# A change to a kernel

A Trainium2 kernel in raw Bass. Each change is traced through the code before it is run; then its result is given, and at the end why.

## The inputs

From the reference program:

~~~python
D_MODEL = 1024
BATCH = 1
SEQ = 256
DEPTH = 2
N_A_LAYERS = DEPTH // 2
N_B_LAYERS = DEPTH - N_A_LAYERS
A_CHUNK = 128
A_GROUPS = 8
A_WIDTH = 2 * D_MODEL
A_GROUP_DIM = A_WIDTH // A_GROUPS
B_HEADS = 16
B_HEAD_DIM = D_MODEL // B_HEADS
B_BLOCK = 256
B_TOPK = 3
B_QCHUNK = 32
N_EXPERTS = 64
TOP_K = 8
N_GROUPS = 8
TOPK_GROUPS = 4
EXPERT_DIM = 256
SHARED_DIM = 256
ROUTED_SCALE = 2.5
MOE_ROW_BLOCK = 128
RMS_EPS = 1e-6
LN_EPS = 1e-5
NEG_INF = -1e30
POOL_GROUPS = 4
POOL_GROUP_DIM = 128
POOL_WIDTH = POOL_GROUPS * POOL_GROUP_DIM
POOL_WINDOWS = (2, 4, 8, 16)
LRU_HEADS = 10
LRU_HEAD_DIM = 128
LRU_WIDTH = LRU_HEADS * LRU_HEAD_DIM
CONV_WIDTH = 4
LRU_C = 8.0
D_FF = 2816
EPS = 1e-6
IN_WIDTH = POOL_WIDTH + 2 * LRU_WIDTH + 2 * D_MODEL
_drawn_inputs = setup_inputs
def setup_inputs(seed=0):
    out = dict(first_inputs(seed))
    for name, value in second_inputs(seed + 1).items():
        if name != "x":
            out[name + "_2"] = value
    return out
def setup_inputs(seed=0):
    import zlib
    import numpy as np
    out = dict(_drawn_inputs(seed))
    spreads = {}
    factors = {'norm_mix': 8.0,
     'norm_ffn': 2.809,
     'a_b_in': 8.0,
     'a_ln_g': 8.0,
     'a_ln_b': 8.0,
     'a_b_s': 8.0,
     'kv_norm': 8.0,
     'kv_ada_b': 8.0,
     'norm_ffn1_2': 4.689,
     'norm_mix_2': 3.841,
     'pool_b_2': 54.765,
     'conv_b_2': 3.251,
     'lru_b_a_2': 48.228,
     'lru_b_x_2': 24.067,
     'norm_ffn2_2': 5.632,
     'final_norm_2': 8.777}
    for name, (base, spread) in spreads.items():
        noise = np.random.default_rng([zlib.crc32(name.encode()), seed]).standard_normal(out[name].shape)
        drawn = base * np.exp(spread * noise) if base else spread * noise
        out[name] = __import__('jax').numpy.asarray(drawn.astype(out[name].dtype))
    for name, factor in factors.items():
        out[name] = (out[name] * factor).astype(out[name].dtype)
    return out
~~~

## The kernel

This version passes the check below. Parts that the changes do not touch are left out, as marked.

~~~python
import concourse.bass as bass
from concourse import mybir
from contextlib import ExitStack
F32 = mybir.dt.float32
F32R = mybir.dt.float32r
BF16 = mybir.dt.bfloat16
I32 = mybir.dt.int32
ALU = mybir.AluOpType
ACT = mybir.ActivationFunctionType
T = 256
D = 1024
KT = 8
# ... lines 13 to 19 left out
GROUPS = [(2 * i, 2) for i in range(16)] + [(32 + 4 * i, 4) for i in range(8)]
TURN = (0, 1) + tuple(23 - i // 2 if i % 2 == 0 else 2 + i // 2 for i in range(22))
BOUND = [-(-(T if p0 < 4 else min(T, 2048 // (p0 - 3))) * n // 128) for p0, n in GROUPS]
AHEAD = 3
class Line:
    def __init__(self, sem):
        self.sem, self.n, self.ops, self.seen, self.outer, self.regs = sem, 0, [], {}, [], {}
    def wait(self, *marks):
        for sem, value in marks:
            if self.seen.get(sem.name, 0) < value:
                self.seen[sem.name] = value
                self.ops.append(lambda e, sem=sem, value=value: e.wait_ge(sem, value))
    def do(self, make, *marks):
        self.wait(*marks)
        self.n += 1
        sem = self.sem
        self.ops.append(lambda e: make(e).then_inc(sem, 1))
        return (sem, self.n)
    def quiet(self, make, *marks):
        self.wait(*marks)
        self.ops.append(make)
    def load(self, key, ap, most):
        self.ops.append(lambda e: self.regs.update({key: e.value_load(ap, min_val=0, max_val=most)}))
# ... lines 43 to 61 left out
        self.ap, self.free = ap, ()
# ... lines 63 to 65 left out
    def take(self):
        s = self.slots[self.i % len(self.slots)]
        self.i += 1
        return s
# ... lines 70 to 80 left out
):
    ctx = ExitStack()
    with ctx:
# ... lines 84 to 87 left out
        X = sb("X", [128, KT, T])
        TT = sb("TT", [128, 11, T])
        RS = sb("RS", [128, 2, T])
        rstd, spare = sb("rstd", [128, 4]), sb("spare", [128, 1])
        ident = sb("ident", [128, 128])
        negid = sb("negid", [128, 128], BF16)
# ... lines 94 to 108 left out
        sm = sb("sm", [128, 932])
        cnt, turn = sb("cnt", [1, 24], I32), sb("turn", [1, 64], I32)
        krow, kcol, ecol = sb("krow", [64, 64]), sb("kcol", [64, 1]), sb("ecol", [64, 1])
        dense = ExitStack()
        def sd(name, shape, dt=F32):
# ... lines 114 to 131 left out
        Yhi, Ylo = sb("Yhi", [128, D], F32R), sb("Ylo", [128, D], F32R)
        SO = sb("SO", [128, 2, 2, 128], BF16)
        ST = sb("ST", [128, T], F32R)
        hT = sb("hT", [128, 2, 128])
        PW = sb("PW", [128, 2, T])
        posm, sel, posS = sb("posm", [128, 2, 64]), sb("sel", [128, 2, 64]), sb("posS", [128, 2, 64])
        perm, key, keyc = sb("perm", [64, 64]), sb("key", [64, 64]), sb("keyc", [64, 4])
        prT = sb("prT", [64, 2, T])
        shi, slo = sb("shi", [128, 2, T], F32R), sb("slo", [128, 2, T], F32R)
        wcol = sb("wcol", [128, 2])
        iota = sb("iota", [128, T])
        PS = [ctx.enter_context(nc.psum_tensor(f"ps{i}", [128, 512], F32)) for i in range(8)]
# ... lines 144 to 147 left out
        def program(plan):
# ... lines 149 to 159 left out
            def mm(o, l, r, start, stop, *w, mark=False, skip=False):
                def make(e):
                    return e.matmul(o, l, r, start=start, stop=stop, skip_group_check=skip)
                return pe.do(make, *w) if mark else pe.quiet(make, *w)
            def mm3(o, wh, wl, xh, xl, start, stop, *w, mark=False, skip=False):
                mm(o, wh, xh, start, False, *w, skip=skip)
                mm(o, wh, xl, False, False, skip=skip)
                return mm(o, wl, xh, False, stop, mark=mark, skip=skip)
            def transpose(o, i, *w, mark=False, n=128):
                def make(e):
                    return e.transpose(o, i, ident[0:n, 0:n])
                return pe.do(make, *w) if mark else pe.quiet(make, *w)
            def A(o, i, f, *w, **kw):
                return act.do(lambda e: e.activation(o, i, f, **kw), *w)
            def tensor2(line, o, a, b, op, *w):
                return line.do(lambda e: e.tensor_tensor(o, a, b, op), *w)
            def scalar2(line, o, a, s1, op0, s2, op1, *w):
                if op1 is None:
                    return line.do(lambda e: e.tensor_scalar(o, a, s1, None, op0=op0), *w)
                return line.do(lambda e: e.tensor_scalar(o, a, s1, s2, op0=op0, op1=op1), *w)
            def stt(line, o, a, s, b, op0, op1, *w):
                return line.do(lambda e: e.scalar_tensor_tensor(o, a, s, b, op0, op1), *w)
            def copy(line, o, i, *w):
                return line.do(lambda e: e.tensor_copy(o, i), *w)
# ... lines 184 to 187 left out
            def split(hi, lo, f, fm, *w):
                mh = A(hi, f, ACT.Copy, fm, *w)
                ml = tensor2(dve, lo, f, hi, ALU.subtract, mh, fm, *w)
                return mh, ml
# ... lines 192 to 245 left out
            def take(srcs, parts=(), view=None, slot=None):
                u = len(order)
                order.append((srcs, parts, view, slot))
                while len(units) <= u or (len(units) < len(plan) and len(pieces) < ntaken[0] + len(parts) + AHEAD):
                    make_unit(plan[len(units)] if plan else order[u])
                split_ahead()
                return units[u]
            def split_ahead():
                while (nsplit[0] < min(ntaken[0] + AHEAD, len(pieces), most_split[0])
                       and (nsplit[0] < NSPLIT or pieces[nsplit[0] - NSPLIT].done)
                       and pieces[nsplit[0]].unit.need < len(order) - 1
                       and not (hold[0] and pieces[nsplit[0]].unit.index >= hold[0])):
                    emit_split()
            def piece(unit, i):
                ntaken[0] += 1
                split_ahead()
                return unit.pieces[i]
            def guard(slots, mark):
                for i in slots:
                    guards[i].append((len(order), mark))
            def used_raw(unit, mark):
                unit.free = (mark,)
            def used(p, mark):
                split_free[p.slot], p.done = (mark,), True
# ... lines 270 to 324 left out
            sp.quiet(lambda e: e.dma_start(cin[0:8, :], c.rearrange("b (n p) -> (b n) p", p=128)).then_inc(s_c, 16))
# ... lines 326 to 364 left out
            for t in range(4):
                at, count, line = 0, 0, act if t == 0 else pool
                for ap, n in vec[t]:
                    line.wait(*([vz[t]] if vz[t] else []))
                    line.quiet(lambda e, t=t, at=at, n=n, ap=ap: e.dma_start(vstage[t][at:at + n, :], ap).then_inc(s_vec[t], 16))
# ... lines 370 to 387 left out
            def late_constants():
# ... lines 389 to 398 left out
                m_krow = const(lambda e: e.iota(ecol[:, :], pattern=[[0, 1]], base=0, channel_multiplier=1,
                                                allow_small_or_imprecise_dtypes=True), z)
                m_kcol = masked_max(sm[0:64, 110:174], krow[:, :], ident[0:64, 0:64], kcol[:, :], m_krow, m_id)
                m_neg = scalar2(dve, negid[:, :], ident[:, :], -1.0, ALU.mult, None, None, m_id)
# ... lines 403 to 430 left out
            def ada_unit(w, vi, q, bias, slot):
# ... lines 432 to 436 left out
                rb = ada_bank[0]
# ... lines 438 to 469 left out
            def norm_tile(k, mx, by=None):
                s = tt.take()
                ms = A(s.ap, X[:, k, :], ACT.Square, mx, *s.free)
# ... lines 473 to 478 left out
            def norm_column():
                norm_flush()
                return A(rstd[:, 0:2], st.ap[:, 0:2], ACT.Sqrt, norm_last[0], m_e6, bias=eps6[:, 0:1])
            def norm_end():
                return norm_rows(norm_column())
            def norm_rows(ma, between=None):
                i = norm_n[0] % 2
                norm_n[0] += 1
                mr = recip(rstd[:, 2:4], rstd[:, 0:2], ma)
                for t in range(2):
                    m = mm(st.ap[:, t * 128:(t + 1) * 128], rstd[:, 2 + t:3 + t].to_broadcast([128, 128]), ident[:, :], True, True,
                           mr, m_id, mark=True, skip=True)
                if between is not None:
                    between()
                mr = A(RS[:, i, :], st.ap[:, 0:T], ACT.Copy, m)
                st.free = (mr,)
                return RS[:, i, :], mr
            def preload(f):
                A(spare[:, :], eps6[:, :], f, m_e6)
            def modulated(R, mR, mx, targets, between=None):
                marks, later = [[] for _ in targets], []
# ... lines 500 to 503 left out
                for k in range(KT):
# ... lines 505 to 507 left out
                    for i, (gs, sh, m_gs, hi, lo, whole, free) in enumerate(targets):
                        t2 = None if whole is not None else tt.take()
                        w = whole(k) if whole is not None else t2.ap
                        wait = (m1, *m_gs, *(free if t2 is None else t2.free))
                        if i or k % 3 == 2:
                            mw = scalar2(dve, w, s.ap, gs[:, k:k + 1], ALU.mult, sh[:, k:k + 1], ALU.add, *wait)
                        else:
                            mw = A(w, s.ap, ACT.Identity, *wait, scale=gs[:, k:k + 1], bias=sh[:, k:k + 1])
# ... lines 516 to 532 left out
            def expert_unit(l, g, which, m_turn=None):
                p0, n = GROUPS[g]
                def expert(j, make):
                    if p0 < 4:
                        return make(p0 + j)
                    return (make, (l, p0 + j), turn[0:1, p0 + j:p0 + j + 1], m_turn)
                def gate_or_up(w):
                    v = w[l].rearrange("e (p k) c -> e p k c", p=128)[:, :, 4 * which:4 * which + 4, :]
                    return lambda e: v[bass.ds(e, 1)].rearrange("e p k c -> (e p) k c")
                if which < 2:
                    return take([expert(j, gate_or_up(w)) for j in range(n) for w in (moe_w_gate, moe_w_up)], (),
                                lambda s: [s[j][:, h * 1024:(h + 1) * 1024].rearrange("p (k c) -> p k c", k=4)
                                           for j in range(n) for h in range(2)], n)
                v = moe_w_down[l].rearrange("e (p k) c -> e p k c", p=128)
# ... lines 547 to 558 stand in the diff
                sd = take((rows(sh_w_down[l], 0, D),), ((0, 2, 0, 512), (0, 2, 512, 1024)))
# ... lines 560 to 571 stand in the diff
                used(g0, m_g0)
                preload(ACT.Sigmoid)
                def shared(unit, j, bk, *w):
                    p = piece(unit, j)
                    for k in range(KT):
                        m = mm3(bk.ap[:, j * T:(j + 1) * T], p.hi[:, k, :], p.lo[:, k, :], xh(k), xl(k), k == 0, k == KT - 1,
# ... lines 578 to 603 stand in the diff
                o = 16
                sc = sm[:, o:o + 128].rearrange("p (t e) -> p t e", t=2); o += 128
                ch = sm[:, o:o + 128].rearrange("p (t e) -> p t e", t=2); o += 128
                tops = sm[:, o:o + 128].rearrange("p (t g k) -> p t g k", t=2, g=8); o += 128
                gsc = sm[:, o:o + 16].rearrange("p (t g) -> p t g", t=2); o += 16
                g8 = sm[:, o:o + 16].rearrange("p (t g) -> p t g", t=2); o += 16
                gm = sm[:, o:o + 16].rearrange("p (t g) -> p t g", t=2); o += 16
                gn = sm[:, o:o + 16].rearrange("p (t g) -> p t g", t=2); o += 16
                cm = sm[:, o:o + 128].rearrange("p (t e) -> p t e", t=2); o += 128
                e8 = sm[:, o:o + 16].rearrange("p (t g) -> p t g", t=2); o += 16
                cr = sm[:, o:o + 128].rearrange("p (t e) -> p t e", t=2); o += 128
                wr = sm[:, o:o + 128].rearrange("p (t e) -> p t e", t=2); o += 128
                ws = sm[:, o:o + 2]; o += 2
                wi = sm[:, o:o + 2]; o += 2
                def grouped(a):
                    return a.rearrange("p t (g e) -> p t g e", g=8)
                def wide(a):
# ... lines 621 to 632 stand in the diff
                        m = dve.do(lambda e, t=t, g=g: e.max(tops[:, t, g, :], ch[:, t, g * 8:g * 8 + 8]), mch)
                m = tensor2(dve, gsc, tops[:, :, :, 0], tops[:, :, :, 1], ALU.add, m)
                for t in range(2):
                    mg = dve.do(lambda e, t=t: e.max(g8[:, t, :], gsc[:, t, :]), m)
                mg = dve.do(lambda e: e.memset(g8[:, :, 4:8], 3e38), mg)
                for t in range(2):
                    m = dve.do(lambda e, t=t: e.match_replace(gm[:, t, :], g8[:, t, :], gsc[:, t, :], -3e38), mg)
                m = scalar2(dve, gn, gm, -3e38, ALU.is_equal, None, None, m)
                mc = tensor2(dve, grouped(cm), grouped(ch), wide(gn), ALU.mult, m)
                m = scalar2(dve, gm, gn, 1e30, ALU.mult, -1e30, ALU.add, m)
                m = tensor2(dve, grouped(cm), grouped(cm), wide(gm), ALU.add, m, mc)
                for t in range(2):
                    me = dve.do(lambda e, t=t: e.max(e8[:, t, :], cm[:, t, :]), m)
                for t in range(2):
                    m = dve.do(lambda e, t=t: e.match_replace(cr[:, t, :], e8[:, t, :], cm[:, t, :], -3e38), me)
                m_sel = scalar2(dve, sel[:, :, :], cr, -3e38, ALU.is_equal, None, None, m, *hh_free)
                m = tensor2(dve, wr, sel[:, :, :], sc, ALU.mult, m_sel)
                m = dve.do(lambda e: e.tensor_reduce(ws, wr, mybir.AxisListType.X, ALU.add), m)
                m = recip(wi, ws, m)
                for t in range(2):
# ... lines 653 to 671 stand in the diff
                mm(pb.ap[:, 64:128], stri[:, :], sel[:, 1, :], False, True, skip=True)
                for i in range(2):
                    mm(pb.ap[0:64, 128:192], ones[:, 0:64], sel[:, i, :], i == 0, i == 1, skip=True)
                for i in range(2):
                    m = mm(pb.ap[0:64, 192:193], sel[:, i, :], ones[:, 0:1], i == 0, i == 1, mark=True, skip=True)
# ... lines 677 to 748 stand in the diff
                        for kk in range(4):
                            k = half * 4 + kk
                            for n in range(6):
                                t, part = n // 3, n % 3
                                m = mm(bk.ap[:, kk * 128:(kk + 1) * 128], XT[:, part, t, k * 128:(k + 1) * 128], SO[:, i, t, :],
                                       n == 0, n == 5, ms, *m_xt, *bk.free, mark=kk == 3 and n == 5, skip=True)
                        dst = XG[:, i, half * 4:half * 4 + 4, :].rearrange("p k s -> p (k s)")
                        if half == 0:
                            m0 = A(dst, bk.ap, ACT.Copy, m, *xg_free[i], *hh_free)
# ... lines 758 to 763 left out
                def expert_of(g, j):
                    p0, n = GROUPS[g]
                    return p0 + j * n // 4
                def places(g):
                    for j in range(4):
                        e = expert_of(g, j)
                        e1 = perm[:, e:e + 1].to_broadcast([64, 32])
                        for i in range(2):
                            m = mm(misc.ap[32 * j:32 * j + 32, i * T:(i + 1) * T], e1, prT[:, i, :], True, True, m_prT, *misc.free,
                                   mark=j == 3, skip=True)
                    mp = A(PW[:, :, :].rearrange("p i t -> p (i t)"), misc.ap, ACT.Copy, m, *pw_free, *hh_free)
                    misc.free = (mp,)
                    return mp
                def combine(n0, n1, last=False):
                    mY, mS = pend[0]
                    for n in range(n0, n1):
                        o = bank[n // 2].ap[:, (n % 2) * T:(n % 2 + 1) * T]
                        mm(o, Yhi[:, n * 128:(n + 1) * 128], ST[:, :], False, False, *mY, mS, skip=True)
                        m = mm(o, Ylo[:, n * 128:(n + 1) * 128], ST[:, :], False, last, mark=True, skip=True)
# ... lines 783 to 791 stand in the diff
                                   k == 0, k == KT - 1, un.here, *m_xg[i], *gu.free, mark=j == 3, skip=True)
                        if last and k % 4 == 3:
                            used_raw(un, m)
                    xg_free[i] = (m,)
                    return m
                def hidden(g, r, m, mp):
                    M, s, hb = tt.take(), tt.take(), tt.take()
                    mM = scalar2(dve, M.ap, PW[:, 0, :], slot0[GROUPS[g][1]][:, r:r + 1], ALU.is_equal, None, None, mp, m_slot, *M.free)
                    mw_ = masked_max(hb.ap, M.ap, PW[:, 1, :], wcol[:, 0:1], mM, *hb.free, *wc_free[0])
                    m1 = A(s.ap, gu.ap[:, 0:T], ACT.Silu, m, *s.free)
                    m2 = stt(dve, hb.ap.rearrange("p (k a) -> p a k", k=2), s.ap.rearrange("p (a k) -> p a k", k=2), wcol[:, 0:1],
                             gu.ap[:, T:2 * T].rearrange("p (a k) -> p a k", k=2), ALU.mult, ALU.mult, m1, mw_)
                    wc_free[0] = (m2,)
                    gu.free, s.free = (m2,), (m2,)
                    return M, mM, hb, m2
                def turned(hb, m2):
                    for k in range(2):
                        m = transpose(misc.ap[:, k * 128:(k + 1) * 128], hb.ap[:, k * 128:(k + 1) * 128], m2, *misc.free, mark=True)
                    hb.free = (m,)
                    mt = A(hT[:, :, :].rearrange("p k s -> p (k s)"), misc.ap[:, 0:256], ACT.Copy, m, *ht_free[0], *hh_free)
                    misc.free = (mt,)
                    return mt
                def slots_to_tokens(M, mM):
                    mS = copy(dve, ST[:, :], M.ap, mM, *st_free[0])
                    M.free = (mS,)
                    return mS
                def down(g, units, mt, last):
                    ym = []
                    for half in range(2):
                        bk = (xa, xb_)[half]
                        for k in range(2):
                            un = units[2]
                            for j in range(4):
                                u = un.raw[expert_of(g, j) - GROUPS[g][0]][:, k * D + half * 512:k * D + half * 512 + 512]
                                m = mm(bk.ap[32 * j:32 * j + 32, :], hT[:, k, 32 * j:32 * j + 32], u, k == 0, k == 1,
                                       un.here, mt, *bk.free, mark=j == 3, skip=True)
                        cs = slice(half * 512, half * 512 + 512)
                        mh = A(Yhi[:, cs], bk.ap, ACT.Copy, m, *y_free[0], *hh_free)
                        ml = tensor2(dve, Ylo[:, cs], bk.ap, Yhi[:, cs], ALU.subtract, mh, m, *y_free[0], *hh_free)
                        bk.free = (ml,)
                        ym += [mh, ml]
                    if last:
# ... lines 834 to 870 stand in the diff
                        gather(ms0, 0, (xa, xb_))
                    mt = turned(hb, m2)
                    combine(0, 8)
                    mS = slots_to_tokens(M, mM)
                    pend[0] = (down(g, units_g, mt, True), mS)
                    if after is not None:
                        pw_free = (mS, m2)
                        mp = places(after)
# ... lines 879 to 885 left out
                ms = [m_last] * KT
# ... lines 887 to 927 left out
            R, mR = norm_rows(A(rstd[:, 0:2], rstd[:, 2:4], ACT.Sqrt, m1, m_e6, scale=1.0 / D, bias=eps6[:, 0:1]))
# ... lines 929 to 937 left out
            marks = [None] * KT
# ... lines 939 to 953 left out
            ready = lambda k: marks[k]
# ... lines 955 to 957 left out
            m_slot, m_krow, m_kcol, m_neg, m_am, m_rc = late_constants()
# ... lines 959 to 983 left out
            for i in range(8):
                bs = bbt[i % 2]
                pool.wait(*bs.free)
                pool.quiet(lambda e, i=i, bs=bs: e.dma_start(bs.ap, a_b_in[0, 2048 + i * 256:2048 + (i + 1) * 256].partition_broadcast(128))
                           .then_inc(s_bb[i % 2], 16))
                for t, (b, m) in enumerate(linear_rows(rows_unit(a_w_in[0], 2048 + i * 256), hhi, hlo, ready)):
# ... lines 990 to 994 left out
                    m2 = A(vs, s.ap, ACT.Gelu_apprx_tanh, m1)
# ... lines 996 to 1006 left out
            sd = sm[:, 100:102]
            for t in range(2):
                m2 = dve.do(lambda e, t=t: e.bn_aggr(mv[:, t, :], stats[:, t, :, :].rearrange("p i s -> p (i s)")), m)
            ma = A(sd, mv[:, :, 1], ACT.Sqrt, m2, m_e5, bias=eps5[:, 0:1])
# ... lines 1011 to 1016 left out
            def spatial(dt, us, mu):
# ... lines 1018 to 1027 left out
                m2 = tensor2(dve, us.ap, us.ap, s.ap, ALU.mult, m1, mu)
# ... lines 1029 to 1051 left out
            def residual_linear(w, gate, mg, kt_ready, xin, xlo_, mx, between, slots=None, ahead=None):
                new = [None] * KT
                for n in range(0, KT, 2):
                    res = linear(w, n * 128, 256, xin, xlo_, kt_ready, slots=slots, ahead=ahead)
                    between(n)
                    norm_flush()
                    for j, (b, m) in enumerate(res):
                        k = n + j
                        g = gate[:, k:k + 1] if gate is not None and not isinstance(gate, float) else gate
                        new[k] = stt(dve, X[:, k, :], b.ap[:, 0:T], g, X[:, k, :], ALU.mult, ALU.add, m, mx[k], *mg)
# ... lines 1062 to 1067 stand in the diff
                if n in (0, 2, 4, 6):
# ... lines 1069 to 1074 stand in the diff
            m_gs = gs_of(1, mod(4), col("norm_ffn", 0, 8), ac_done[4], vc[0])
            mx, m_hid = moe(0, mx, GS[:, 8:16], mod(3), (m_gs, ac_done[3]), (m_hid,), (m_h,), early,
                            lambda n, new: [norm_tile(k, new[k]) for k in (n, n + 1)])
            guard(range(NEXP, NEXP + NSIDE), m_hid)
            row_banks = Ring([bank[6], bank[5]])
            v_units = [rows_unit(kv_w_v, 0, 14)]
            for slot in (2, 3, 0):
                fill.pop(0)(slot)
            ma = norm_column()
            fill.pop(0)(1)
            ada_flush()
            m_g1 = gs_of(2, mod(13), col("kv_norm", 0, 8), ac_done[13], vc[0])
# ... lines 1087 to 1089 left out
            R, mR = norm_rows(ma, more_split)
# ... lines 1091 to 1131 left out
            NP = 4
            Sb = [Slot(PH[:, 6144 + i * 384:6144 + (i + 1) * 384]) for i in range(NP)]
            PT = [Slot(PH[:, 6144 + (NP + i) * 384:6144 + (NP + i + 1) * 384]) for i in range(NP)]
# ... lines 1135 to 1137 left out
            def scores(h):
                b, p0 = score_banks.take(), 64 * (h % 2)
# ... lines 1140 to 1142 left out
                S = Sb[h % NP]
# ... lines 1144 to 1158 left out
            def turn_probs(h):
                S, tb = Sb[h % NP], prob_banks.take()
                for j in range(3):
                    mt = transpose(tb.ap[:, j * 128:(j + 1) * 128], S.ap[:, j * 128:(j + 1) * 128], hs[h], *tb.free, mark=j == 2)
                S.free = (mt,)
                P = PT[h % NP]
                mp = A(P.ap, tb.ap[:, 0:384], ACT.Copy, mt, *P.free)
                tb.free = (mp,)
                hs[h] = mp
            def values(h):
                P, mp, p0 = PT[h % NP], hs[h], 64 * (h % 2)
# ... lines 1170 to 1247 left out
            while head[0] < 21:
# ... lines 1249 to 1251 left out
                if fill:
                    fill.pop(0)(spread.pop(0))
            while fill:
                fill.pop(0)(spread.pop(0))
            ada_flush()
            m_spc = softplus()
            lin_banks = Ring(bank[0:4])
            guard(range(5, 10), hid[7][1])
# ... lines 1260 to 1265 stand in the diff
            m_gg = tensor2(dve, GS[:, 0:8], col("final_norm", 0, 8), col("norm_ffn1_2", 0, 8), ALU.mult, vc[0])
            by = sm[:, 0:16].rearrange("p (k c) -> p k c", c=2)
            m = stt(dve, by[:, :, 1], col("final_norm", 0, 8), 1.0 / D, col("final_norm", 0, 8), ALU.mult, ALU.mult, vc[0])
            m_by = copy(dve, by[:, :, 0], meanm[:, 0:8], m, m_mean)
            pe.wait(m_by)
            ready_tab = [None] * KT
            def ready2(k):
# ... lines 1273 to 1287 left out
            def after(n, new):
# ... lines 1289 to 1338 left out
            def ffn(w_up, w_down, mx, free, gnext, twice=False):
                hid = [None] * 22
                for i in range(11):
                    if i == 0:
                        ra = linear(w_up, i * 256, 256, xh, xl, ready2, late=2, mid=norm_flush)
                        if twice:
                            R, mR, first_norm = norm_twice()
                        else:
                            R, mR = norm_end()
# ... lines 1348 to 1351 left out
                    for b, m in ra:
                        s, t1 = tt.take(), tt.take()
                        m1 = tensor2(dve, s.ap, b.ap[:, 0:T], R, ALU.mult, m, mR, *s.free)
                        b.free = (m1,)
                        m2 = A(t1.ap, s.ap, ACT.Silu, m1, *t1.free)
# ... lines 1357 to 1359 left out
                    for j, (b, m) in enumerate(rb_):
                        t1, m2 = ss[j]
# ... lines 1362 to 1373 left out
            AB = [PH[:, i * T:(i + 1) * T] for i in range(10)]
            IV = [PH[:, 2560 + i * T:2560 + (i + 1) * T] for i in range(10)]
            HB = PH[:, 5120:7680]
# ... lines 1377 to 1380 left out
            PB = [PH[:, o + i * 272:o + (i + 1) * 272] for i in range(6)]
# ... lines 1382 to 1389 left out
            def mixer(l, mx, m_hid, gnext):
# ... lines 1391 to 1398 left out
                def lru(step, i, res):
# ... lines 1400 to 1419 left out
                    def gates():
                        lw = take((lw_a[:, 2 * i:2 * i + 2, :], lw_x[:, 2 * i:2 * i + 2, :]))
                        for j, (v, mv) in enumerate(vs, 2 * i):
# ... lines 1423 to 1426 left out
                            ma = A(AB[j], b.ap[:, 0:T], ACT.Sigmoid, m, bias=col("lru_b_a", l * 10 + j))
# ... lines 1428 to 1608 left out
            for unit in units:
                first = 0
                for old in unit.before:
                    sp.wait(*old.free)
                    first = max(first, old.index + 1)
                for i in unit.span:
                    for at, mark in guards[i]:
                        if first <= at <= unit.index:
                            sp.wait(mark)
                for dst, src in unit.loads:
                    if isinstance(src, tuple):
                        src, reg, place, mark = src
                        if reg not in sp.regs:
                            sp.regs[reg] = None
                            sp.wait(mark)
                            sp.load(reg, place, 63)
                        sp.quiet(lambda e, dst=dst, src=src, reg=reg, i=unit.slot:
                                 e.dma_start(dst, src(sp.regs[reg])).then_inc(s_raw[i], 16))
                    else:
                        sp.quiet(lambda e, dst=dst, src=src, i=unit.slot: e.dma_start(dst, src).then_inc(s_raw[i], 16))
            for q in range(4):
                t, h = q % 2, q // 2 * 512
                sp.wait(mo[q])
                sp.quiet(lambda e, t=t, h=h: e.dma_start(out[0, t * 128:(t + 1) * 128, h:h + 512], OUT[:, t, h:h + 512]).then_inc(s_out, 16))
            sp.wait((s_out, 64))
            return order, (pe, act, dve, pool, sp)
        order, _ = program([])
        _, (pe, act, dve, pool, sp) = program(order)
# ... lines 1637 to 1677 left out
~~~

## The check

Each version is built for the chip and then run in the instruction-level simulator with its race detector on. The run must end, and the outputs must be finite and agree with the reference within bounds. A version can fail by a data race, a semaphore race, a deadlock, NaN or inf, wrong values, a read of memory that it has not written, or a refusal by the build. The simulator fills memory that was never written with NaN and refuses most reads of bytes that still belong to an earlier tile.

## Change 1, to the kernel above

~~~diff
--- before.py
+++ after.py
@@ -547,12 +547,14 @@
                 return take([expert(j, lambda e: v[bass.ds(e, 1)].rearrange("e p k c -> (e p) k c")) for j in range(n)], (),
                             lambda s: [s[j].rearrange("p (k c) -> p k c", k=2) for j in range(n)], n)
             def moe(l, mx, gs, sh, m_gs, hh_free, h_free, early, final):
-                preload(ACT.Sqrt)
-                R, mR = norm_end()
                 gu, xa, xb_, misc = bank[4], bank[5], bank[6], bank[7]
+                sg_bank, su_bank, row_bank = bank[5], bank[3], (bank[0], bank[1], bank[2], bank[4])
                 xh, xl = (lambda k: hhi[:, k, :]), (lambda k: hlo[:, k, :])
                 whole = lambda k: Yf[:, k, :]
-                most_split[0] = ntaken[0] + 4
+                def splits(n=1):
+                    most_split[0] = nsplit[0] + n
+                    split_ahead()
+                ma = norm_column()
                 ru = piece(take((rows(moe_router[l], 0, 64),), ((0, KT, 0, 64),), slot=0), 0)
                 sg = take((rows(sh_w_gate[l], 0, 256),), columns(KT, 2))
                 su = take((rows(sh_w_up[l], 0, 256),), columns(KT, 2))
@@ -560,12 +562,24 @@
                 hold[0] = len(order)
                 early.append(expert_unit(l, 0, 2))
                 g0 = piece(sg, 0)
+                R, mR = norm_rows(ma, splits)
                 rb = bank[6]
                 done = []
+                xt_marks = [None] * 4
+                def token_rows(q, ready):
+                    t, half, bk = q // 2, q % 2, row_bank[q]
+                    for kk in range(4):
+                        def make(e, kk=kk):
+                            return e.matmul(bk.ap[:, kk * 128:(kk + 1) * 128], whole(half * 4 + kk)[:, t * 128:(t + 1) * 128], ident[:, :],
+                                            start=kk == 0, stop=kk == 3, is_transpose=True, skip_group_check=True)
+                        pe.wait(*ready(half * 4 + kk), *bk.free)
+                        xt_marks[q] = pe.do(make) if kk == 3 else pe.quiet(make)
                 def products(k, marks):
-                    for p, o, bk in ((ru, rb.ap[0:64, 0:T], rb), (g0, gu.ap[:, 0:T], gu)):
+                    for p, o, bk in ((ru, rb.ap[0:64, 0:T], rb), (g0, sg_bank.ap[:, 0:T], sg_bank)):
                         done.append(mm3(o, p.hi[:, k, :], p.lo[:, k, :], xh(k), xl(k), k == 0, k == KT - 1,
                                         p.mh, p.ml, *marks[0][k], *bk.free, mark=k == KT - 1))
+                    if k in (4, 5):
+                        token_rows(2 * k - 8, lambda k: marks[0][k])
                 ready, = modulated(R, mR, mx, [(gs, sh, m_gs, hhi, hlo, whole, (*hh_free, *h_free))], products)
                 m_router, m_g0 = done[-2:]
                 used(ru, m_router)
@@ -578,26 +592,19 @@
                                 p.mh, p.ml, *bk.free, mark=k == KT - 1)
                     used(p, m)
                     return m
-                xt_marks = [None] * 4
-                def token_rows(q):
-                    t, half, bk = q // 2, q % 2, bank[q]
-                    for kk in range(4):
-                        def make(e, kk=kk):
-                            return e.matmul(bk.ap[:, kk * 128:(kk + 1) * 128], whole(half * 4 + kk)[:, t * 128:(t + 1) * 128], ident[:, :],
-                                            start=kk == 0, stop=kk == 3, is_transpose=True, skip_group_check=True)
-                        pe.wait(*ready(half * 4 + kk), *bk.free)
-                        xt_marks[q] = pe.do(make) if kk == 3 else pe.quiet(make)
                 def xt_part(q, i):
                     return XT[:, i, q // 2, :].rearrange("p (k h a) -> p h a k", k=8, h=2)[:, q % 2]
-                def part_copy(q, i):
-                    xt_marks[q] = A(xt_part(q, i), bank[q].ap.rearrange("p (a k) -> p a k", k=8), ACT.Copy, xt_marks[q], *hh_free)
-                    bank[q].free = (xt_marks[q],)
-                def part_off(q, i):
-                    xt_marks[q] = mm(bank[q].ap, negid[:, :], xt_part(q, i), False, True, xt_marks[q], m_neg, mark=True, skip=True)
+                def part_copies(i):
+                    for q in (0, 2, 1, 3):
+                        xt_marks[q] = A(xt_part(q, i), row_bank[q].ap.rearrange("p (a k) -> p a k", k=8), ACT.Copy, xt_marks[q], *hh_free)
+                        row_bank[q].free = (xt_marks[q],)
+                def parts_off(i):
+                    for q in (0, 2, 1, 3):
+                        xt_marks[q] = mm(row_bank[q].ap, negid[:, :], xt_part(q, i), False, True, xt_marks[q], m_neg, mark=True, skip=True)
                 s = tt.take()
                 me = A(s.ap[0:64, :], rb.ap[0:64, 0:T], ACT.Copy, m_router, *s.free)
-                token_rows(0)
-                token_rows(1)
+                splits()
+                token_rows(1, ready)
                 for t in range(2):
                     m = transpose(rb.ap[:, t * 64:t * 64 + 64], s.ap[0:64, t * 128:(t + 1) * 128], me, mark=True, n=64)
                 s.free = (m,)
@@ -621,12 +628,17 @@
                     return a.unsqueeze(3).to_broadcast([128, 2, 8, 8])
                 msc = A(sc, rb.ap[:, 0:128].rearrange("p (t e) -> p t e", t=2), ACT.Sigmoid, m)
                 rb.free = (msc,)
-                m_g1 = shared(sg, 1, gu)
-                part_copy(0, 0)
-                part_copy(1, 0)
-                token_rows(2)
-                token_rows(3)
+                token_rows(3, ready)
                 m_rows = xt_marks[3]
+                m_g1 = shared(sg, 1, sg_bank)
+                part_copies(0)
+                parts_off(0)
+                splits()
+                part_copies(1)
+                shared(su, 0, su_bank)
+                parts_off(1)
+                part_copies(2)
+                m_xt = xt_marks
                 mch = tensor2(dve, ch, sc, rbias[:, l, :].unsqueeze(1).to_broadcast([128, 2, 64]), ALU.add, msc, (s_rb, 16))
                 for t in range(2):
                     for g in range(8):
@@ -653,19 +665,6 @@
                     m_w = scalar2(dve, wr[:, t, :], wr[:, t, :], wi[:, t:t + 1], ALU.mult, 2.5, ALU.mult, m)
                 m_iota = pool.do(lambda e: e.iota(iota[:, :], pattern=[[1, T]], base=0, channel_multiplier=0,
                                                   allow_small_or_imprecise_dtypes=True), *hh_free)
-                part_off(0, 0)
-                part_off(1, 0)
-                part_copy(2, 0)
-                part_copy(3, 0)
-                part_copy(0, 1)
-                part_copy(1, 1)
-                shared(su, 0, xa)
-                part_off(2, 0)
-                part_off(3, 0)
-                part_copy(2, 1)
-                part_copy(3, 1)
-                part_off(0, 1)
-                part_off(1, 1)
                 pb = bank[6]
                 mm(pb.ap[:, 0:64], stri[:, :], sel[:, 0, :], True, True, m_sel, m_stri, *pb.free, skip=True)
                 mm(pb.ap[:, 64:128], ones[:, :], sel[:, 0, :], True, False, skip=True)
@@ -677,72 +676,26 @@
                 m1 = stt(dve, posm[:, :, :], pb.ap[:, 0:128].rearrange("p (t e) -> p t e", t=2), 1.0, sel[:, :, :], ALU.add, ALU.mult, m, *hh_free)
                 mk = stt(dve, key[:, :], pb.ap[0:64, 128:192], 64.0, krow[:, :], ALU.mult, ALU.add, m_krow)
                 mk1 = stt(dve, keyc[:, 0:1], pb.ap[0:64, 192:193], 64.0, kcol[:, :], ALU.mult, ALU.add, m_kcol)
+                m_pos = scalar2(dve, posm[:, :, :], posm[:, :, :], 1.0, ALU.subtract, None, None, m1)
                 mc = copy(dve, keyc[:, 2:3], pb.ap[0:64, 192:193])
                 pb.free = (mc,)
-                m_pos = scalar2(dve, posm[:, :, :], posm[:, :, :], 1.0, ALU.subtract, None, None, m1)
+                def onehot(g, r, i, *w):
+                    p0, n = GROUPS[g]
+                    c = 128 // n
+                    p4 = (posm if p0 < 4 else posS)[:, :, p0:p0 + n].unsqueeze(3).to_broadcast([128, 2, n, c])
+                    i4 = iota[:, c * r:c * r + c].unsqueeze(1).unsqueeze(1).to_broadcast([128, 2, n, c])
+                    return tensor2(dve, SO[:, i, :, :].rearrange("p t (e s) -> p t e s", e=n), p4, i4, ALU.is_equal,
+                                   m_pos, m_iota, *w, *so_free[i], *hh_free)
+                xg_free, so_free, y_free, st_free, ht_free, wc_free = [(), ()], [(), ()], [()], [hh_free], [()], [()]
+                ms0 = onehot(0, 0, 0)
                 mk = scalar2(dve, key[:, :], key[:, :], keyc[:, 0:1], ALU.is_gt, None, None, mk, mk1)
                 mk = dve.do(lambda e: e.tensor_reduce(keyc[:, 1:2], key[:, :], mybir.AxisListType.X, ALU.add), mk)
                 m_perm = scalar2(dve, perm[:, :], iota[0:64, 0:64], keyc[:, 1:2], ALU.is_equal, None, None, mk, m_iota)
-                most_split[0] = 1 << 30
-                split_ahead()
-                m_u = shared(su, 1, xa)
-                part_off(2, 1)
-                part_off(3, 1)
-                part_copy(0, 2)
-                part_copy(1, 2)
-                for i, (a_, ma) in enumerate(((posm[:, :, :], m_pos), (wr, m_w))):
-                    for t in range(2):
-                        m = transpose(misc.ap[0:64, i * 256 + t * 128:i * 256 + (t + 1) * 128], a_[:, t, :], ma, *misc.free, mark=True)
-                m_prT = A(prT[:, :, :], misc.ap[0:64, :].rearrange("p (i t) -> p i t", i=2), ACT.Copy, m, *hh_free)
-                misc.free = (m_prT,)
-                mm(pb.ap[0:1, 128:192], ecol[:, :], perm[:, :], True, True, m_perm, mc, m_krow, skip=True)
-                mm(pb.ap[0:1, 192:256], keyc[:, 2:3], perm[:, :], True, True, skip=True)
-                for t in range(2):
-                    m = mm(pb.ap[:, t * 64:t * 64 + 64], prT[:, 0, t * 128:(t + 1) * 128], perm[:, :], True, True, m_prT, mark=True, skip=True)
-                m_turn = copy(dve, turn[:, :], pb.ap[0:1, 128:192], m)
-                m_pos = copy(dve, posS[:, :, :], pb.ap[:, 0:128].rearrange("p (t e) -> p t e", t=2), *hh_free)
-                for c0, c1, n in ((0, 16, 2), (16, 24, 4)):
-                    src = pb.ap[0:1, 192 + 32 * (n // 4):224 + 32 * (n // 4)]
-                    mc = dve.do(lambda e, c0=c0, c1=c1, n=n, src=src: e.tensor_reduce(
-                        sm[0:1, 868 + c0:868 + c1], src.rearrange("p (g e) -> p g e", e=n), mybir.AxisListType.X, ALU.max))
-                m_cnt = copy(dve, cnt[:, :], sm[0:1, 868:892], mc)
-                pb.free = (mc,)
-                preload(ACT.Silu)
-                marks = []
-                for j in range(2):
-                    s, t1 = tt.take(), tt.take()
-                    m1 = A(s.ap, gu.ap[:, j * T:(j + 1) * T], ACT.Silu, m_g1, *s.free)
-                    m2 = tensor2(dve, t1.ap, s.ap, xa.ap[:, j * T:(j + 1) * T], ALU.mult, m1, m_u, *t1.free)
-                    mh, ml = split(shi[:, j, :], slo[:, j, :], t1.ap, m2, *hh_free)
-                    s.free, t1.free = (m2,), (mh, ml)
-                    marks.append((mh, ml))
-                gu.free, xa.free = (m1,), (m2,)
-                part_copy(2, 2)
-                part_copy(3, 2)
-                m_xt = xt_marks
-                for n in range(KT):
-                    if n % 4 == 0:
-                        p = piece(sd, n // 4)
-                    o, c = bank[n // 2].ap[:, (n % 2) * T:(n % 2 + 1) * T], n % 4 * 128
-                    for k in range(2):
-                        m = mm3(o, p.hi[:, k, c:c + 128], p.lo[:, k, c:c + 128], shi[:, k, :], slo[:, k, :],
-                                k == 0 and n % 2 == 0, False, p.mh, p.ml, *marks[k], *bank[n // 2].free, mark=k == 1, skip=True)
-                    if n % 4 == 3:
-                        used(p, m)
-                guard(range(10, 16), m)
-                xg_free, so_free, y_free, st_free, ht_free, wc_free = [(), ()], [(), ()], [()], [()], [()], [()]
+                m_u = shared(su, 1, su_bank)
+                guard((14, 15), m_u)
                 m_xg = [None, None]
-                for a_ in (Yhi, Ylo, ST):
-                    m_zero = pool.do(lambda e, a_=a_: e.memset(a_[:, :].bitcast(F32), 0.0), *hh_free, m_rows, ready(KT - 1)[1])
-                pe.wait(m_zero)
-                pend = [((m_zero,), m_zero)]
-                def onehot(g, r, i):
-                    p0, n = GROUPS[g]
-                    c = 128 // n
-                    p4 = posS[:, :, p0:p0 + n].unsqueeze(3).to_broadcast([128, 2, n, c])
-                    i4 = iota[:, c * r:c * r + c].unsqueeze(1).unsqueeze(1).to_broadcast([128, 2, n, c])
-                    return tensor2(dve, SO[:, i, :, :].rearrange("p t (e s) -> p t e s", e=n), p4, i4, ALU.is_equal,
-                                   m_pos, m_iota, *so_free[i], *hh_free)
+                y_free[0] = (m_rows, ready(KT - 1)[1])
+                pend = [None]
                 def gather(ms, i, banks):
                     for half in range(2):
                         bk = banks[half]
@@ -783,9 +736,11 @@
                     if n1 == KT:
                         y_free[0], st_free[0] = (m,), (m,)
                     return m
-                def gate_up(g, i, units, last):
+                def gate_up(g, i, units, last, mid=None):
                     for k in range(KT):
                         un = units[k // 4]
+                        if k == 4 and mid is not None:
+                            mid()
                         for j in range(4):
                             u = un.raw[expert_of(g, j) - GROUPS[g][0]].rearrange("p (h k c) -> p k h c", h=2, k=4)[:, k % 4]
                             m = mm(gu.ap[32 * j:32 * j + 32, :].rearrange("p (h c) -> p h c", h=2), XG[:, i, k, 32 * j:32 * j + 32], u,
@@ -834,37 +789,96 @@
                         used_raw(un, m)
                     ht_free[0] = (m,)
                     return ym
-                def chunk(g, r, units, mp, ms):
+                def chunk(g, r, units, mp, ms, last):
                     if r == BOUND[g]:
                         return
+                    final_one = last and r == BOUND[g] - 1
                     for line in (pe, act, dve):
                         line.open_if(("cnt", l, g), 128 // GROUPS[g][1] * r)
                     gather(ms, 1, (gu, misc))
-                    ms = onehot(g, r + 1, 1) if r + 1 < BOUND[g] else None
+                    ms = onehot(g, r + 1, 1, *in_order) if r + 1 < BOUND[g] else None
                     combine(0, 3)
-                    m = gate_up(g, 1, units, False)
+                    m = gate_up(g, 1, units, final_one)
                     combine(3, 6)
                     M, mM, hb, m2 = hidden(g, r, m, mp)
                     mt = turned(hb, m2)
                     combine(6, 8)
                     mS = slots_to_tokens(M, mM)
-                    pend[0] = (down(g, units, mt, False), mS)
-                    chunk(g, r + 1, units, mp, ms)
+                    pend[0] = (down(g, units, mt, final_one), mS)
+                    chunk(g, r + 1, units, mp, ms, last)
                     for line in (pe, act, dve):
                         line.close_if()
-                pw_free = ()
-                mp = places(0)
-                gather(onehot(0, 0, 0), 0, (xa, xb_))
+                g, after, pw_free, in_order = TURN[0], TURN[1], (), ()
+                gather(ms0, 0, (bank[0], bank[1]))
+                for i, (a_, ma) in enumerate(((posm[:, :, :], m_pos), (wr, m_w))):
+                    for t in range(2):
+                        m = transpose(misc.ap[0:64, i * 256 + t * 128:i * 256 + (t + 1) * 128], a_[:, t, :], ma, *misc.free, mark=True)
+                m_prT = A(prT[:, :, :], misc.ap[0:64, :].rearrange("p (i t) -> p i t", i=2), ACT.Copy, m, *hh_free)
+                misc.free = (m_prT,)
+                preload(ACT.Silu)
+                marks = []
+                for j in range(2):
+                    s, t1 = tt.take(), tt.take()
+                    m1 = A(s.ap, sg_bank.ap[:, j * T:(j + 1) * T], ACT.Silu, m_g1, *s.free)
+                    m2 = tensor2(dve, t1.ap, s.ap, su_bank.ap[:, j * T:(j + 1) * T], ALU.mult, m1, m_u, *t1.free)
+                    mh, ml = split(shi[:, j, :], slo[:, j, :], t1.ap, m2, *hh_free)
+                    s.free, t1.free = (m2,), (mh, ml)
+                    marks.append((mh, ml))
+                sg_bank.free, su_bank.free = (m1,), (m2,)
+                splits(2)
+                mp = []
+                def tables():
+                    mm(pb.ap[0:1, 128:192], ecol[:, :], perm[:, :], True, True, m_perm, mc, m_krow, skip=True)
+                    mm(pb.ap[0:1, 192:256], keyc[:, 2:3], perm[:, :], True, True, skip=True)
+                    for t in range(2):
+                        m = mm(pb.ap[:, t * 64:t * 64 + 64], prT[:, 0, t * 128:(t + 1) * 128], perm[:, :], True, True, m_prT, mark=True, skip=True)
+                    mp.extend((places(0), m))
+                units_g = early[:]
+                m = gate_up(g, 0, units_g, False, tables)
+                mp, m_tab = mp
+                M, mM, hb, m2 = hidden(g, 0, m, mp)
+                m_turn = copy(dve, turn[:, :], pb.ap[0:1, 128:192], m_tab)
+                m_posS = copy(dve, posS[:, :, :], pb.ap[:, 0:128].rearrange("p (t e) -> p t e", t=2), *hh_free)
+                for c0, c1, n in ((0, 16, 2), (16, 24, 4)):
+                    src = pb.ap[0:1, 192 + 32 * (n // 4):224 + 32 * (n // 4)]
+                    mc = dve.do(lambda e, c0=c0, c1=c1, n=n, src=src: e.tensor_reduce(
+                        sm[0:1, 868 + c0:868 + c1], src.rearrange("p (g e) -> p g e", e=n), mybir.AxisListType.X, ALU.max))
+                m_cnt = copy(dve, cnt[:, :], sm[0:1, 868:892], mc)
+                pb.free = (mc,)
+                ms1 = onehot(g, 1, 1)
+                ms0 = onehot(after, 0, 0)
+                for n in range(KT):
+                    if n % 4 == 0:
+                        p = piece(sd, n // 4)
+                    o, c = bank[n // 2].ap[:, (n % 2) * T:(n % 2 + 1) * T], n % 4 * 128
+                    for k in range(2):
+                        m = mm3(o, p.hi[:, k, c:c + 128], p.lo[:, k, c:c + 128], shi[:, k, :], slo[:, k, :],
+                                k == 0 and n % 2 == 0, False, p.mh, p.ml, *marks[k], *bank[n // 2].free, mark=k == 1, skip=True)
+                    if n % 4 == 3:
+                        used(p, m)
+                guard(range(10, 14), m)
+                mt = turned(hb, m2)
+                mS = slots_to_tokens(M, mM)
+                pend[0] = (down(g, units_g, mt, False), mS)
+                gather(ms0, 0, (xa, xb_))
+                for line in (pe, act, dve):
+                    line.wait(m_cnt)
+                    line.load(("cnt", l, g), cnt[0:1, g:g + 1], T)
+                chunk(g, 1, units_g, mp, ms1, True)
+                pw_free = (mS, m2)
+                mp = places(after)
+                in_order = (m_posS,)
                 for step, g in enumerate(TURN):
+                    if step == 0:
+                        continue
                     after = TURN[step + 1] if step + 1 < len(TURN) else None
-                    units_g = [early.pop(0) if early else expert_unit(l, g, i, m_turn) for i in range(3)]
-                    ms1 = onehot(g, 1, 1) if BOUND[g] > 1 else None
+                    units_g = [expert_unit(l, g, i, m_turn) for i in range(3)]
+                    ms1 = onehot(g, 1, 1, *in_order) if BOUND[g] > 1 else None
                     if after is not None:
-                        ms0 = onehot(after, 0, 0)
+                        ms0 = onehot(after, 0, 0, *in_order)
                     for line in (pe, act, dve):
-                        line.wait(m_cnt)
                         line.load(("cnt", l, g), cnt[0:1, g:g + 1], T)
-                    chunk(g, 1, units_g, mp, ms1)
+                    chunk(g, 1, units_g, mp, ms1, False)
                     m = gate_up(g, 0, units_g, True)
                     M, mM, hb, m2 = hidden(g, 0, m, mp)
                     if after is not None:
@@ -1062,6 +1076,10 @@
                         b.free = (new[k],)
                         norm_tile(k, new[k])
                 return new, m
+            def ends(n, left):
+                if n == 4:
+                    most_split[0] = ntaken[0] + left + 2
+                    preload(ACT.Sqrt)
             Hh, Hl = (lambda k: HH[:, k, :]), (lambda k: HL[:, k, :])
             early = []
             def between(n):
@@ -1069,6 +1087,7 @@
                     fill.pop(0)(9)
                 if n == 2:
                     early.extend(expert_unit(0, 0, i) for i in range(2))
+                ends(n, 4)
             mx, m_hid = residual_linear(a_w_out[0], mod(2), (ac_done[2],), lambda k: hid[k], Hh, Hl, mx, between,
                                         [2, 3, 4, 0, 1, 2, 3, 4])
             ada_flush()
@@ -1260,6 +1279,7 @@
             def between(n):
                 if n == 6:
                     early.extend(expert_unit(1, 0, i) for i in range(2))
+                ends(n, 2)
             mx, m_hid = residual_linear(b_w_o[0], mod(8), (ac_done[8],), lambda k: hid[k], lambda k: HH[:, 21 - k, :], lambda k: HL[:, 21 - k, :],
                                         mx, between, ahead=wo_units)
             m_gs = gs_of(4, mod(10), col("norm_ffn", 8, 8), ac_done[10], vc[0])
~~~

### Trace

1. Diff, in order.
   - Head of `moe`: `preload(ACT.Sqrt)` goes to `ends`. `norm_column` and `norm_rows(ma, splits)` replace `norm_end`. The gate product moves to bank 5, up to bank 3, token rows to banks 0, 1, 2, 4.
   - `token_rows(0)` and `(2)` run inside `products` at k = 4 and 5. Part copies and subtractions become loops.
   - `most_split[0] = 1 << 30` is gone. `splits` steps `nsplit` instead.
   - `onehot` reads `posm` for p0 < 4. `guard(range(10,16))` splits in two.
   - The zero memsets of `Yhi`, `Ylo`, `ST` vanish and `pend` starts as None.
   - Group 0 is peeled: its row block 0 now precedes blocks 1 to 3. `chunk` gains `last`, `gate_up` gains `mid`.
   - `ends(n, left)` is called in both residual linears.

2. Early transposes. q = 2k-8 gives q = 0 at k = 4 and q = 2 at k = 5. Both have half = 0 and read `whole(0..3)`. `marks[0][0..3]` exist by then, and each hi/lo split waits for the mark of `whole`. q = 1 and 3 follow with `ready` for k 4..7. The open sums sit in banks 6 and 5 and the transposes in 0 and 2, so no `start` clears bits of an open group (the Trainium skill's PSUM page confines the clear to one bank). Closed.

3. Part loops. Copy 0, off 0, copy 1, off 1, copy 2: each `xt_marks[q]` alternates ACT and PE, and each side waits for the other. Bank 4 is also `gu`: does `gate_up` overwrite rows still being copied? `row_bank[3].free` is the same Slot as `gu.free` and holds copy 2's mark, and `gate_up` waits on `*gu.free`. Banks 0 and 1 are protected likewise before `gather(ms0, 0, (bank[0], bank[1]))`. Whether `gather` sets `free` lies in left-out lines. The old calls with `xa` and `xb_` used the same function.

4. Banks 5 and 3 of the shared expert. `shared(sg, 1, sg_bank)` starts columns T..2T with j = 0 complete. The activations read both, then `sg_bank.free, su_bank.free = (m1,), (m2,)`. `down` writes `xa`, bank 5, after m1, and the sd product writes bank 3 after m2. The marks from j = 1 cover j = 0 by engine order.

5. Split counts, with N the pieces taken at the end of the residual linear. `ends` caps at ntaken + left + 2, which is N+2 if the last pair takes `left` pieces. Layer 0 contracts 2048 rows, twice layer 1's 1024, matching left 4 against 2. ru and g0 take N and N+1. `splits` in `norm_rows` adds N+2 (sg 1), the next N+3 (su 0), the next N+4 (su 1), and `splits(2)` adds N+5 and N+6 (sd). Each is below ntaken+3: at `splits(2)` ntaken is N+5, so the limit is N+8. Every piece is split before its use, given the slot ring permits.
   After that `most_split` stays N+7. Who raises it for the next weight pieces? `more_split` exists for the norm after layer 0; its body and the lines at the end of `moe` that must also release `hold` are left out. This stays open: an unsplit piece would have no marks and the trace would fail.

6. `onehot` with `posm`. Groups 0 and 1 have p0 = 0 and 2. `expert_unit` loads experts p0 + j directly for these, so sorted place equals expert number there and `posm` columns match `posS`. `m_pos` is now the subtraction by 1 and is never reassigned. Group 23 is the first to read `posS`; its `onehot` gets `*in_order` = `m_posS`. The group 0 chunks run with `in_order` empty but read `posm`. Correct.

7. Bank 6 tables. `tables` waits for `m_perm` and `mc`, and runs at k == 4, before `mc` is rebound. It writes turn, counts and posS rows. `m_turn` waits for `m_tab`, the last table matmul, and the DVE copies after it sit behind that wait. `pb.free = (mc,)` then guards `xb_` in `down`. `places(0)` reads `perm` after `m_perm` on the same PE line, and `prT` after `m_prT`. `misc.free` goes m_prT, then the PW copy, then `turned`.

8. Y buffers without memset. `whole` is `Yf`, apparently the same bytes as `Yhi` and `Ylo`. `y_free[0] = (m_rows, ready(KT - 1)[1])`: m_rows is token_rows(3), last issued of the four, and matmuls complete in order. The second mark covers the final split. `down` writes all four 32-row strips and both 512-column halves, ST is written whole, and the first `combine` comes only after `pend` is set. No unwritten bytes are read.

9. Order of blocks for group 0. BOUND[0] = 256*2/128 = 4, so chunks r = 1, 2, 3 follow block 0. r = 1 combines block 0's Y, r = 2 that of r = 1, and r = 3 next; step 1 combines the latest. A skipped branch leaves the older Y pending, with the same numeric marks if the left-out `close_if` compensates, as for every group. `final_one` is true at r = 3, so `used_raw` marks gate, up and down units after their last reader.

10. PW reuse. `pw_free = (mS, m2)` holds block 0's marks, yet chunks 1 to 3 read PW later. Can `places(after)` overwrite it on ACT too soon? In a taken chunk ACT runs the hT copy of `turned`, which waits for the PE transposes, which wait for the chunk's m2; m2 waits for mw_, and that for mM, both PW readers. The new PW copy comes later on ACT, so it is ordered through that chain. A skipped chunk reads nothing.

11. Guards. Slots 14 and 15 take `m_u`, 10 to 13 the last sd matmul. `hhi` and `hlo` are 8*256*4 = 8192 bytes each if fp32, the size of one expert slot, and their last reader is su 1. If 14 and 15 are these, the split fits; the layout is left out. Expert units of later groups are taken after both guards.

12. SO, XG and counters. `onehot(g,1,1)` writes SO 1 and `onehot(1,0,0)` SO 0 after `gather` read it. XG 0 is rewritten after `gate_up` sets `xg_free[0]`. `line.wait(m_cnt)` precedes the first `line.load` on all three engines, and later loads follow it in each stream. The tt slots M, s, hb are consumed before further takes. SP waits for `m_turn` only on units after the early ones, so no cycle appears.

13. Weighing. No printed line shows a fault. The riskiest new access is the PW rewrite after the peeled group, closed by the `m2` wait in `turned`. What remains is the unseen reset of `most_split` and the slot layout behind the two guards. Forecast: the version passes, with a build failure or a race at those places as the residual risk.

Verdict before the run: it passes the check (chance of passing: 73 in 100).

### Result

The version deadlocked.

~~~text
DeadlockException: Deadlock detected!
simulate(): machine quiescent with 57 timeline(s) still parked — deadlock:
  core 0 I-274: parked on SemWait { wait: SyncWait { sync_type: semaphore, id: 100, ant_name: Some("s_pe"), wait_mode: sem_ge_imm, wait_value: Some(2074), wait_reg: None }, receive_overhead_ns: 0 }
  core 0 I-36214: parked on SemWait { wait: SyncWait { sync_type: semaphore, id: 101, ant_name: Some("s_act"), wait_mode: sem_ge_imm, wait_value: Some(240), wait_reg: None }, receive_overhead_ns: 11 }
  core 0 I-43221: parked on SemWait { wait: SyncWait { sync_type: semaphore, id: 100, ant_name: Some("s_pe"), wait_mode: sem_ge_imm, wait_value: Some(411), wait_reg: None }, receive_overhead_ns: 8 }
  core 0 I-47986: parked on SemWait { wait: SyncWait { sync_type: semaphore, id: 100, ant_name: Some("s_pe"), wait_mode: sem_ge_imm, wait_value: Some(1956), wait_reg: None }, receive_overhead_ns: 35 }
[cut]
~~~

## Trying a fix

The printed part, cut after four of 57 timelines, names no engine. Waits for `s_act` 240 and `s_pe` 411 stand beside waits for `s_pe` 1956 and 2074, so something early waits for late PE marks. The old loop emptied `early` with `early.pop(0)`; the change uses `units_g = early[:]`. The only printed `early = []` precedes layer 0, and layer 1's `between` extends the same list. Layer 1 thus holds six units, and `units[0]` to `units[2]` are layer 0's. With `final_one`, `used_raw` overwrites their `free` with layer 1 marks. SP, reusing those slots in layer 0, waits for them through `old.free`; layer 0 cannot continue without its loads. One large wait is likely SP's. The repair is to remove the three units when taken; popping also gives layer 1 its own weights.

~~~diff
--- before.py
+++ after.py
@@ -834,5 +834,5 @@
                         m = mm(pb.ap[:, t * 64:t * 64 + 64], prT[:, 0, t * 128:(t + 1) * 128], perm[:, :], True, True, m_prT, mark=True, skip=True)
                     mp.extend((places(0), m))
-                units_g = early[:]
+                units_g = [early.pop(0) for _ in range(3)]
                 m = gate_up(g, 0, units_g, False, tables)
                 mp, m_tab = mp
~~~

Each `moe` receives two early units, appends one and now removes all three, so layer 1 reads and releases only its own units, and layer 0's `free` marks stay in layer 0. No byte is added. The deadlock may have hidden a second fault: the later value of `most_split`, the split guards on slots 10 to 15, or a bank race in the peeled group. The trace closed most of these, which leaves moderate risk. Chance of passing: 77 in 100.

The patched version passed the check.

The run confirms that the deadlock ends once the three units leave `early`, and that none of the second faults feared in the forecast shows in the check. It does not show which engine each printed wait belongs to; the patched version was not run on a chip. The patch cures the fault and keeps the peeled group whole. No other printed line takes units from `early`. Of the three second faults that the forecast names, the trace had closed only the bank race; steps 5, 11 and 13 had left the value of `most_split` and the slots behind the guards open.

## Why change 1 failed

The rule comes from the code. SP's loads are emitted only after the whole program is traced, and `sp.wait(*old.free)` uses the last value that `used_raw` stored, so that last mark must be reachable without any load that waits for it. A layer 1 mark on a layer 0 unit is not, where its slot is loaded again in layer 0. Which later units list it in `unit.before` is decided in left-out lines; that the patch ends the deadlock agrees with such a reuse. Before the change, `early.pop(0) if early else expert_unit(l, g, i, m_turn)` emptied the list and kept to that.

A chip would hang too, since the cycle is in the emitted semaphore waits; the Trainium skill's page on debugging hangs lists unsatisfiable waits as a cause.

The trace in hindsight. No step visited `units_g = early[:]`. Step 1 left it out, and step 9 accepted that `used_raw` "marks gate, up and down units after their last reader" without asking which units they are in layer 1. Step 12 ended "so no cycle appears" after looking, among SP's waits, only at `m_turn`, not at the `free` marks that SP waits for. Step 13's "No printed line shows a fault" was false for the same reason, since the faulty line is printed in the diff.

A count of list entries on the second `moe` call, six against an expected three, would have exposed it.

The open point of step 5, the reset of `most_split`, is unchanged in the patched version, which passes. The PW rewrite of step 10 also stands there and passes.

To carry over. When a peeled loop step replaces a `pop` by a copy of a list shared between calls, count the list at the second call. Where waits are emitted after tracing from a mutable `free` mark, check that the last value stored in that mark can be reached without the loads that wait for it.
